# A change to a kernel

A Trainium2 kernel in raw Bass. Each change is traced through the code before it is run; then its result is given, and at the end why.

## The inputs

From the reference program:

~~~python
D_MODEL = 1024
BATCH = 1
SEQ = 256
DEPTH = 1
ATT_HEADS = 8
ATT_HEAD_DIM = 64
ATT_QK_WIDTH = ATT_HEADS * 2 * ATT_HEAD_DIM
ATT_V_WIDTH = ATT_HEADS * 2 * ATT_HEAD_DIM
BLOCK_Q = 128
SSM_WIDTH = 512
SSM_GROUP = 16
SSM_GROUPS = SSM_WIDTH // SSM_GROUP
SSM_STATE = 64
DT_MIN = 0.001
DT_MAX = 0.1
N_BRANCH = 2
IN_WIDTH = 2 * ATT_QK_WIDTH + ATT_V_WIDTH + SSM_WIDTH + N_BRANCH * D_MODEL
N_GROUPS = 4
EXPERTS_PER_GROUP = 8
N_EXPERTS = N_GROUPS * EXPERTS_PER_GROUP
EXPERT_FF = 256
TOP_K_INNER = 2
PLE_DIM = 256
EPS = 1e-6
kernel_name = 'hybrid_s5_diffattn_hiermoe_ple'
~~~

The reference program's inputs, by name, type and shape:

~~~text
x: float32 [1, 256, 1024]
p: float32 [1, 1, 256, 256]
attn_norm_g: float32 [1, 1024]
w_in: float32 [1, 1024, 5632]
b_gate: float32 [1, 2048]
q_norm_g: float32 [1, 2, 64]
k_norm_g: float32 [1, 2, 64]
lam_qk: float32 [1, 4, 64]
subln_g: float32 [1, 128]
w_attn_up: float32 [1, 1024, 1024]
ssm_lam_re: float32 [1, 32, 64]
ssm_lam_im: float32 [1, 32, 64]
ssm_log_step: float32 [1, 32]
ssm_b_re: float32 [1, 32, 64, 16]
ssm_b_im: float32 [1, 32, 64, 16]
ssm_c_re: float32 [1, 32, 16, 64]
ssm_c_im: float32 [1, 32, 16, 64]
ssm_d: float32 [1, 32, 16]
w_glu: float32 [1, 512, 512]
b_glu: float32 [1, 512]
w_ssm_up: float32 [1, 512, 1024]
w_out: float32 [1, 1024, 1024]
ffn_norm_g: float32 [1, 1024]
w_router_group: float32 [1, 1024, 4]
b_router_group: float32 [1, 4]
w_router_expert: float32 [1, 4, 1024, 8]
b_router_expert: float32 [1, 4, 8]
w_exp_gate: float32 [1, 4, 8, 1024, 256]
w_exp_up: float32 [1, 4, 8, 1024, 256]
w_exp_down: float32 [1, 4, 8, 256, 1024]
ple_norm_g: float32 [1, 1024]
w_ple_gate: float32 [1, 1024, 1024]
w_ple: float32 [1, 256, 1024]
~~~

## The kernel

This version passes the check below. Parts that the changes do not touch are left out, as marked.

~~~python
from contextlib import ExitStack
import math
import numpy as np
import concourse.bass as bass
from concourse import mybir
F32 = mybir.dt.float32
F32R = mybir.dt.float32r
I32 = mybir.dt.int32
ALU = mybir.AluOpType
ACT = mybir.ActivationFunctionType
AX = mybir.AxisListType.X
P = 128
S = 256
T = S // P
D = 1024
KC = D // P
HEADS = 8
DH = 64
SSMW = 512
SG = 32
NST = 64
SH = 16
ST = SG * NST // P
HALF = 128
LEVELS = 7
NG = 4
NE = 8
FF = 256
EPS = 1e-6
LAM_INIT = 0.8 - 0.6 * math.exp(-0.3 * 0)
SCALE = DH ** -0.5
NEG = -1e30
GELU_C = 2.0 * math.sqrt(2.0 / math.pi)
ROUND = 1.5 * 2.0 ** 23
# ... lines 35 to 37 left out
NRAW = 8
NSPL = 4
AHEAD = 3
PIECE = 2048
P_U = 0
P_QKV = 2
P_G = 14
P_GLU = P_G + 6
P_UP = 23
P_AT = 25
P_WO = 29
P_PLE = 33
N_PRE = 34
PER_BLOCK = 3 * NE
TILE_AT = {6 + j: j for j in range(ST)}
YT_AT = {k + 3: j for k, j in TILE_AT.items()}
HALF_PIECES = 2 * (P_G - P_QKV)
QN_AT = {4 * i + 4: i for i in range(4)}
QT_AT = {4 * i + 8 + h: (i, h) for i in range(4) for h in range(2)}
G_U, G_Q, G_K, G_V, G_G, G_GLU, G_UP, G_AT, G_WO, G_PLE = 0, 1, 3, 5, (7, 8, 9, 11), 10, 12, 14, 16, 18
C_BG, C_LR, C_LI, C_BGLU, C_D, C_SUB, C_QG, C_KG, C_LS = 0, 16, 32, 48, 52, 56, 57, 58, 64
def moe_order():
    order = [("g", 0, 0), ("g", 0, 1)]
    for e in range(NE):
        if e + 1 < NE:
            order += [("g", e + 1, 0), ("g", e + 1, 1)]
        order.append(("d", e, 0))
    return order
MOE = moe_order()
class Steps:
    def __init__(self, eng, sem):
        self.eng, self.sem, self.n, self.base = eng, sem, 0, 0
    def add(self, ins):
        ins.then_inc(self.sem, 1)
        self.n += 1
        return ins
    def wait(self):
        self.eng.wait_ge(self.sem, self.base + self.n)
    def do(self, ins):
        self.add(ins)
        self.wait()
def build(nc, a, out):
    ctx = ExitStack()
    with ctx:
        def sb(name, shape, dt=F32, stack=None):
            return (stack or ctx).enter_context(nc.sbuf_tensor(name, shape, dt))
        def sem(name):
            return ctx.enter_context(nc.semaphore(name))
# ... lines 86 to 117 left out
        ohc = sb("ohc", [P, T, 8])
        wl8 = sb("wl8", [P, T, NE + 1])
        wc = sb("wc", [P, NE + 1])
        cnt = sb("cnt", [P, 8])
        plan = sb("plan", [P, 2], I32)
# ... lines 123 to 167 left out
        yl = sb("yl", [P, D], F32R, stack=p3)
        pm = sb("pm", [P, T, P], F32R, stack=p3)
        pT = sb("pT", [P, S], F32R, stack=p3)
        sg = sb("sg", [P, FF], stack=p3)
# ... lines 172 to 183 left out
        def psum(name, shape):
            return ctx.enter_context(nc.psum_tensor(name, shape, F32))
        pj = psum("pj", [P, 2, 1024])
        sc = psum("sc", [P, 2, 512])
        tp = psum("tp", [P, 512])
        ov = psum("ov", [P, 512])
        xt_banks0 = [pj[:, k // 2, 512 * (k % 2):512 * (k % 2) + 512] for k in range(4)]
        xt_banks = [sc[:, 0, :], sc[:, 1, :], tp[:], ov[:]]
        raw_in = [sem(f"raw_in{i}") for i in range(NRAW)]
        hi_done = sem("hi_done")
# ... lines 194 to 254 left out
        m_ptp = sem("m_ptp")
        m_pt, m_wc = sem("m_pt"), sem("m_wc")
        m_sig, m_act = sem("m_sig"), sem("m_act")
        m_tp, m_ach, m_acl = sem("m_tp"), sem("m_ach"), sem("m_acl")
        m_yh, m_yl = sem("m_yh"), sem("m_yl")
        m_sc, m_add = sem("m_sc"), sem("m_add")
        wl_done = sem("wl_done")
# ... lines 262 to 268 left out
        def level(i, part):
            L = 2 ** i
            c, s = (pw[:, r, i, :].unsqueeze(2).to_broadcast([P, ST, L]) for r in range(2))
            return L, c, s, ptab[:, 0, :, 0:L], ptab[:, 1, :, 0:L], ptab[:, part, :, L:2 * L]
        def full(eng, G):
            eng.wait_ge(piece_used, last_piece[G] + 1)
        def read_count(G):
            return G // 2 + 2
        w_in = a["w_in"][0].rearrange("(p h c) n -> h p c n", h=2, c=4)
        def cols(w, c0):
            return [w[h, :, :, c0:c0 + 512] for h in range(2)]
# ... lines 280 to 294 left out
        pre += [half for pair in zip(cols(wo_w, 0), cols(wo_w, 512)) for half in pair] + [pl_w]
        assert len(pre) == N_PRE
        ple = cols(pg_w, 0) + cols(pg_w, 512)
        wg_e = a["w_exp_gate"][0].rearrange("n e (p h c) f -> (n e) h p (c f)", h=2, c=4)
# ... lines 299 to 304 left out
        def _(sp):
            def load(i, halves, b=0):
                if i >= NRAW:
                    sp.wait_ge(piece_used, b * PER_BLOCK + (i - NRAW + 1))
                for dst, src in halves(raw[:, i % NRAW, :]):
                    sp.dma_start(dst, src).then_inc(raw_in[i % NRAW], 16)
            def plain(src):
                k = src.shape[1]
                def halves(slot):
                    d = slot.rearrange("p (c n) -> p c n", c=k)
                    return [(d[:, 0:k // 2], src[:, 0:k // 2]), (d[:, k // 2:], src[:, k // 2:])]
                return halves
            for t in range(T):
                sp.dma_start(xin[:, t], xd[:, t]).then_inc(x_in, 16)
            for n in range(N_PRE):
                load(n, plain(pre[n]))
                if n == 0:
# ... lines 322 to 332 left out
            def block_loads(b, group):
                for i, (kind, e, h) in enumerate(MOE):
                    ex = group * NE + e
                    def halves(slot):
                        d = slot.rearrange("p (w n) -> p w n", w=2)
                        if kind == "g":
                            return [(d[:, w], m[bass.ds(ex, 1), h].rearrange("a p n -> (a p) n"))
                                    for w, m in enumerate((wg_e, wu_e))]
                        s = wd_e[bass.ds(ex, 1)].rearrange("a p (w n) -> (a p) w n", w=2)
                        return [(d[:, w], s[:, w]) for w in range(2)]
                    load(N_PRE + i, halves, b)
            with sp.Fori(0, NG) as b:
                block_loads(b, b)
            sp.wait_ge(plan_done, 1)
            nb = sp.value_load(plan[0:1, 0:1], min_val=NG, max_val=NG + 1)
            gx = sp.value_load(plan[0:1, 1:2], min_val=0, max_val=NG - 1)
            with sp.If(nb > NG):
                block_loads(NG, gx)
            for j in range(4):
                load(N_PRE + j, plain(ple[j]), nb)
            for i in range(2):
                sp.wait_ge(o_ready, i + 1)
# ... lines 355 to 357 left out
        def _(pool):
# ... lines 359 to 375 left out
            def inv_root(ap, width, dim, done):
                st.do(g.tensor_scalar(ap, ap, 1.0 / dim, EPS, ALU.mult, ALU.add))
                g.tensor_tensor(ap, ap, half_c[:, 0:width], ALU.pow).then_inc(done, 1)
            pool.wait_ge(xsq, 1)
            inv_root(nrm[:, 0:2], 2, D, xrs)
            def rload(dst, src):
                pool.dma_start(dst, src).then_inc(router_in, 16)
# ... lines 383 to 401 left out
            def rotate_back(j):
                b = j % 2
                pool.wait_ge(scan_done, j + 1)
                if j >= 2:
                    pool.wait_ge(y_pe, j - 1)
                c, s = (ptab[:, i, j, :].unsqueeze(1).to_broadcast([P, 4, HALF]) for i in range(2))
                r4 = rr[:, b, :].rearrange("p (a t) -> p a t", a=4)
                st.add(g.tensor_tensor(so[:, b, :].rearrange("p (a t) -> p a t", a=4), r4, c, ALU.mult))
                st.do(g.tensor_tensor(pp2[:].rearrange("p (a t) -> p a t", a=4), r4, s, ALU.mult))
                g.tensor_tensor(so[:, b, 0:256], so[:, b, 0:256], pp2[:, 256:512], ALU.subtract)
                g.tensor_tensor(so[:, b, 256:512], so[:, b, 256:512], pp2[:, 0:256], ALU.add).then_inc(rot_done, 1)
                pool.wait_ge(rot_done, j + 1)
# ... lines 414 to 422 left out
            for i in (1, 2):
                pool.wait_ge(xsq, i + 1)
                inv_root(nrm[:, 2 * i:2 * i + 2], 2, D, xrs)
                if i == 1:
                    zeros = mask[:, 0:P]
                    for buf, done in ((yh, m_yh), (yl, m_yl)):
                        g.tensor_copy(buf[:].rearrange("p (c n) -> p c n", c=KC),
                                      zeros.unsqueeze(1).to_broadcast([P, KC, P])).then_inc(done, 1)
                    g.tensor_copy(pT[:].rearrange("p (t n) -> p t n", t=T),
                                  zeros.unsqueeze(1).to_broadcast([P, T, P])).then_inc(m_pt, 1)
        @block.scalar
        def _(act):
            e = nc.scalar
            st = Steps(act, act_step)
            def split_hi(i, b=0):
                act.wait_ge(raw_in[i % NRAW], b * (32 * PER_BLOCK // NRAW) + 32 * (i // NRAW + 1))
                if i >= NSPL:
                    act.wait_ge(piece_used, b * PER_BLOCK + (i - NSPL + 1))
                e.activation(whi[:, i % NSPL, :], raw[:, i % NRAW, :], ACT.Copy).then_inc(hi_done, 1)
# ... lines 442 to 455 left out
            def square_sums(dst, src, k, done):
                for t in range(T):
                    ins = e.activation(dst[:, t], src[:, t], ACT.Square, accum_out=nrm[:, k + t:k + t + 1])
                ins.then_inc(done, 1)
# ... lines 460 to 462 left out
            act.wait_ge(small_pe, 1)
            e.activation(col[:], ov[:, 0:80], ACT.Copy).then_inc(col_done, 1)
            act.wait_ge(col_done, 1)
            e.activation(subg[:], col[:, C_SUB:C_SUB + 1], ACT.Copy, scale=1.0 - LAM_INIT)
# ... lines 467 to 470 left out
            def chunks_hi(filled, banks, gain):
                for k, bank in enumerate(banks):
                    act.wait_ge(filled, k + 1)
                    for q in range(2):
                        c = 2 * k + q
                        e.activation(ah[:, c, :], bank[:, q * S:q * S + S], ACT.Copy,
                                     scale=gains[:, gain, c:c + 1]).then_inc(ah_done, 1)
# ... lines 478 to 483 left out
            act.wait_ge(pt_pe, 1)
            e.activation(pth[:], tp[:].rearrange("p (c s) -> p c s", c=2), ACT.Copy).then_inc(pth_done, 1)
            def u_evac():
                full(act, G_U)
                e.activation(uT[:].rearrange("p k s -> p (k s)"), pj[:, G_U % 2, :], ACT.Copy)\
                    .then_inc(pj_read[G_U % 2], 1)
            def qk_squares(i):
                full(act, G_Q + i)
                if i:
                    act.wait_ge(pj_read[(G_Q + i - 1) % 2], read_count(G_Q + i - 1))
                else:
                    act.wait_ge(bm_done, 1)
                for q in range(16):
                    ins = e.activation(qsq[:].rearrange("p t n -> p (t n)")[:, DH * q:DH * q + DH],
                                       pj[:, (G_Q + i) % 2, DH * q:DH * q + DH], ACT.Square,
                                       accum_out=nrm[:, 16 + q:17 + q])
                ins.then_inc(ssq_done, 1)
            def qk_norm(i):
                act.wait_ge(qk_rs, i + 1)
                if i:
                    act.wait_ge(qt_pe, 2 * i)
                src, dst = pj[:, (G_Q + i) % 2, :], qn[:].rearrange("p t n -> p (t n)")
                for q in range(16):
                    ins = e.activation(dst[:, DH * q:DH * q + DH], src[:, DH * q:DH * q + DH], ACT.Copy,
                                       scale=nrm[:, 16 + q:17 + q])
                ins.then_inc(pj_read[(G_Q + i) % 2], 1)
            def qt_evac(i, half):
                act.wait_ge(qt_pe, 2 * i + half + 1)
                h0 = 4 * (i % 2) + 2 * half
                gc = C_QG if i < 2 else C_KG
                e.activation((qT if i < 2 else kT)[:, h0:h0 + 2, :].rearrange("p h s -> p (h s)"), tp[:], ACT.Copy,
                             scale=col[:, gc:gc + 1]).then_inc(qt_done, 1)
            def v_evac(i):
                G = G_V + i
                full(act, G)
                e.activation(v[:, :, 512 * i:512 * i + 512], pj[:, G % 2, :].rearrange("p (t n) -> p t n", t=2),
                             ACT.Copy).then_inc(pj_read[G % 2], 1)
            def g_evac(i):
                G = G_G[i]
                full(act, G)
                for b in range(4):
                    ins = e.activation(gT[:, 4 * i + b, :], pj[:, G % 2, b * S:b * S + S], ACT.Identity,
                                       bias=col[:, C_BG + 4 * i + b:C_BG + 4 * i + b + 1])
                ins.then_inc(pj_read[G % 2], 1)
# ... lines 528 to 531 left out
            for n in range(P_QKV, P_G):
                split_hi(n + AHEAD)
                if n == P_QKV + 1:
                    act.wait_ge(b_pe, 1)
# ... lines 536 to 546 left out
            for j in range(HEADS + 3):
                if j < HEADS + 2:
                    split_hi(P_G + j + AHEAD)
                if j >= 3:
                    act.wait_ge(ot_pe, j - 2)
                    e.activation(oh[:, j - 3, :], tp[:, 0:S], ACT.Copy, scale=subg[:, 0:1]).then_inc(oh_done, 1)
                if j in (3, HEADS):
                    act.wait_ge(z_done, 1 if j == 3 else 2)
                    e.activation(zh[:], y[:], ACT.Copy).then_inc(z_hi, 1)
                if 1 <= j <= HEADS:
                    act.wait_ge(wt_pe, j)
                    e.activation(wT[:], tp[:, 0:384], ACT.Copy).then_inc(wt_done, 1)
                if j < HEADS:
                    act.wait_ge(max_done, j + 1)
# ... lines 561 to 571 left out
                if 1 <= j <= HEADS:
                    act.wait_ge(o_full, j)
                    if j >= 2:
                        act.wait_ge(o_done, j - 1)
                    for qb in range(2):
                        ins = e.activation(osq[:, qb], ov[:, qb * P:qb * P + P], ACT.Square, accum_out=oss[:, qb:qb + 1])
                    ins.then_inc(o_sq, 1)
                if j == HEADS:
                    act.wait_ge(pj_read[G_G[3] % 2], read_count(G_G[3]))
                    e.activation(gT[:, 8:16], gT[:, 8:16], ACT.Sigmoid).then_inc(g_sig, 1)
                    e.activation(gT[:, 0:8], gT[:, 0:8], ACT.Sigmoid).then_inc(g_sig, 1)
                if j == HEADS - 1:
                    full(act, G_GLU)
                    for b in range(4):
                        ins = e.activation(f8[:, b, :], pj[:, G_GLU % 2, b * S:b * S + S], ACT.Sigmoid,
                                           bias=col[:, C_BGLU + b:C_BGLU + b + 1])
                    ins.then_inc(pj_read[G_GLU % 2], 1)
            for n in range(P_UP + 1, N_PRE):
                split_hi(n + AHEAD)
                if n in (P_AT + 2, P_WO):
                    i = 0 if n < P_WO else 1
                    act.wait_ge(mix_done, i + 1)
                    e.activation(ah[:, 4 * i:4 * i + 4, :], gT[:, 4 * i:4 * i + 4, :], ACT.Copy).then_inc(ah_done, 1)
            act.wait_ge(pj_read[0], read_count(G_WO))
            act.wait_ge(pj_read[1], read_count(G_WO + 1))
            for k in (2, 3):
                act.wait_ge(xt_pe, 4 + k + 1)
                e.activation(f8[:, 2 * k:2 * k + 2].rearrange("p c s -> p (c s)"), xt_banks[k], ACT.Copy)\
                    .then_inc(f8_done, 1)
            square_sums(xn2, x1, 2, xsq)
            e.activation(xnh[:], x1[:], ACT.Copy).then_inc(xnh_done, 1)
            act.wait_ge(ple_pe, 1)
            e.activation(pp[:, 1, :], pj[:, (G_PLE + 1) % 2, :], ACT.Copy).then_inc(pj_read[(G_PLE + 1) % 2], 1)
            act.wait_ge(lg_in, 1)
            e.activation(rt[:, :, 48:52], rt[:, :, 44:48], ACT.Exp).then_inc(lg_exp, 1)
            act.wait_ge(lg_in, 2)
            e.activation(rt[:, :, 90:91], rt[:, :, 89:90], ACT.Exp).then_inc(lg_exp, 1)
            full(act, G_PLE)
            e.activation(pp[:, 0, :], pj[:, G_PLE % 2, :], ACT.Copy).then_inc(pj_read[G_PLE % 2], 1)
            def tokens_hi():
                e.activation(hgh[:], hgf, ACT.Copy).then_inc(m_hgh, 1)
            act.wait_ge(m_hgf, 1)
            tokens_hi()
            act.wait_ge(plan_done, 1)
            nb = act.value_load(plan[0:1, 0:1], min_val=NG, max_val=NG + 1)
            with act.Fori(0, nb) as b:
                def act_hi(x):
                    act.wait_ge(m_tp, b * NE + (x + 1))
                    e.activation(ach[:, x % 2], tp[:, 0:FF].rearrange("p (r n) -> p r n", r=2), ACT.Copy).then_inc(m_ach, 1)
                for i, (kind, x, h) in enumerate(MOE):
                    if kind == "g" and h == 1 and x >= 1:
                        act_hi(x - 1)
                    split_hi(N_PRE + i + AHEAD, b)
                    if i == 4:
                        act.wait_ge(m_ptp, b + 1)
                        act.wait_ge(m_sc, (b + 1) * T)
                        e.activation(pT[:], ov[:, 0:S], ACT.Copy).then_inc(m_pt, 1)
                    if kind == "g" and h == 1:
                        act.wait_ge(piece_used, b * PER_BLOCK + (N_PRE + i + 1))
                        if x == 0:
                            act.wait_ge(m_wc, b + 1)
                        e.activation(sg[:], pj[:, 0, 512 * (x % 2):512 * (x % 2) + FF], ACT.Sigmoid,
                                     scale=wc[:, NE:NE + 1])\
                            .then_inc(m_sig, 1)
                    if kind == "d" and x == NE - 2:
                        act_hi(NE - 1)
                        act.wait_ge(m_hgf, b + 2)
                        tokens_hi()
                act.wait_ge(piece_used, b * PER_BLOCK + (N_PRE + PER_BLOCK))
                e.activation(yh[:], sc[:].rearrange("p a n -> p (a n)"), ACT.Copy).then_inc(m_yh, 1)
            act.wait_ge(router_in, 16 * 9)
            act.wait_ge(m_add, (nb + 1) * T)
            chunks_hi(xt3, xt_banks, 2)
            split_hi(N_PRE + 3, nb)
            square_sums(xn2, x1, 4, xsq)
            act.wait_ge(xrs, 3)
            for i in range(2):
                act.wait_ge(piece_used, nb * PER_BLOCK + (N_PRE + 2 * i + 2))
                for t in range(T):
                    ins = e.activation(f8[:, 4 * i + 2 * t:4 * i + 2 * t + 2].rearrange("p c s -> p (c s)"),
                                       pj[:, i, 512 * t:512 * t + 512], ACT.Sigmoid, scale=nrm[:, 4 + t:5 + t])
                ins.then_inc(pl_sig, 1)
        @block.vector
        def _(dve):
            w = nc.vector
            st = Steps(dve, dve_step)
            def split_lo(i, b=0):
                dve.wait_ge(hi_done, b * PER_BLOCK + (i + 1))
                w.tensor_tensor(wlo[:, i % NRAW, :], raw[:, i % NRAW, :], whi[:, i % NSPL, :].bitcast(F32),
                                ALU.subtract).then_inc(lo_done, 1)
            dve.wait_ge(small_in, 160)
            w.tensor_copy(smt[64:80, :].rearrange("p (g s) -> p g s", g=2),
                          lst[64:80, :].unsqueeze(2).to_broadcast([16, 2, NST])).then_inc(ls_done, 1)
            dve.wait_ge(vec_in, 32)
            lq = lamq[:].rearrange("o (a b d) -> o a b d", a=2, b=2)
            lp = lamp[:].rearrange("o (a d) -> o a d", a=2)
            st.do(w.tensor_tensor(lp, lq[:, :, 0], lq[:, :, 1], ALU.mult))
            w.reduce_sum(lams[0:1, 0:2], lp, AX).then_inc(lam_row, 1)
            dve.wait_ge(xrs, 1)
            for t in range(T):
                ins = w.tensor_scalar(xn[:, t], xin[:, t], nrm[:, t:t + 1], None, ALU.mult)
            ins.then_inc(xnd, 1)
            split_lo(0)
            dve.wait_ge(lam_exp, 1)
            st.do(w.tensor_tensor(lams[0:1, 0:1], lams[0:1, 2:3], lams[0:1, 3:4], ALU.subtract))
            w.tensor_scalar(lams[0:1, 0:1], lams[0:1, 0:1], LAM_INIT, None, ALU.add).then_inc(lam_sum, 1)
            def chunks_lo(base, banks, gain, done):
                for k, bank in enumerate(banks):
                    dve.wait_ge(ah_done, base + 2 * k + 2)
                    for q in range(2):
                        c = 2 * k + q
                        ins = w.scalar_tensor_tensor(
                            out=al[:, c, :], in0=bank[:, q * S:q * S + S], scalar=gains[:, gain, c:c + 1],
                            in1=ah[:, c, :].bitcast(F32), op0=ALU.mult, op1=ALU.subtract)
                    if k % 2:
                        ins.then_inc(done[k // 2], 1)
            chunks_lo(0, xt_banks0, 0, pj_read)
            split_lo(1)
            def V(i):
                return ss[:, i, :]
            def tt_(o, x, z, op):
                return w.tensor_tensor(o, x, z, op)
# ... lines 694 to 705 left out
            w.tensor_scalar(V(6), V(6), -1.0, math.pi / 2, ALU.mult, ALU.add).then_inc(th_done, 1)
            split_lo(2)
            st.add(tt_(V(8), lr, lr, ALU.mult))
            st.do(tt_(V(9), li, li, ALU.mult))
# ... lines 710 to 723 left out
            w.tensor_copy(ini[:, 0:1], pw[:, 1, LEVELS, 0:1]).then_inc(pow_done, 1)
            split_lo(3)
            st.add(tt_(V(10), V(3), V(7), ALU.mult))
            st.do(tt_(V(11), V(3), V(5), ALU.mult))
# ... lines 728 to 738 left out
            def spread(col_):
                return col_.unsqueeze(2).to_broadcast([P, ST, SH])
# ... lines 741 to 750 left out
            dve.wait_ge(pth_done, 1)
            tt_(ptl[:], tp[:].rearrange("p (c s) -> p c s", c=2), pth[:].bitcast(F32), ALU.subtract)\
                .then_inc(ptl_done, 1)
            for i in range(LEVELS):
# ... lines 755 to 761 left out
                if i >= 3:
                    split_lo(P_QKV + i - 1)
            dve.wait_ge(im_done, LEVELS + 1)
            dve.wait_ge(c_pe, 1)
            for r, bank in enumerate((ov, tp)):
                src = bank[:].rearrange("p (j g h) -> p j g h", j=ST, g=2)
                dst = cm[:, r].rearrange("p j (g h) -> p j g h", g=2)
# ... lines 769 to 805 left out
            def y_evac(c):
                dve.wait_ge(y_pe, 4 * c + 4)
                dve.wait_ge(pj_read[G_U % 2], read_count(G_U))
                w.scalar_tensor_tensor(out=y[:, c, :], in0=uT[:, c, :], scalar=col[:, C_D + c:C_D + c + 1],
                                       in1=ov[:, 0:S], op0=ALU.mult, op1=ALU.add).then_inc(y_read, 1)
            for k in range(5, max(YT_AT) + 1):
                if k in TILE_AT:
                    scan_tile(TILE_AT[k])
                if YT_AT.get(k, 0) % 4 == 3:
                    y_evac(YT_AT[k] // 4)
                if k % 2 == 0 and 6 <= k < HALF_PIECES:
                    split_lo(P_QKV + k // 2 + AHEAD)
            yf, tf = y[:].rearrange("p k s -> p (k s)"), tt[:].rearrange("p a n -> p (a n)")
            def gelu_argument():
                dve.wait_ge(y_read, 4)
                st.do(tt_(tf, yf, yf, ALU.mult))
                st.do(w.tensor_scalar(tf, tf, 0.044715, 1.0, ALU.mult, ALU.add))
                tt_(tf, tf, yf, ALU.mult).then_inc(gelu_in, 1)
            def gelu_product():
                dve.wait_ge(gelu_sig, 1)
                tt_(yf, yf, tf, ALU.mult).then_inc(z_done, 1)
            for j in range(HEADS + 3):
                if j >= 3:
                    dve.wait_ge(oh_done, j - 2)
                    w.scalar_tensor_tensor(out=ol[:, j - 3, :], in0=tp[:, 0:S], scalar=subg[:, 0:1],
                                           in1=oh[:, j - 3, :].bitcast(F32), op0=ALU.mult, op1=ALU.subtract)\
                        .then_inc(ol_done, 1)
# ... lines 833 to 847 left out
                if j < HEADS + 2:
                    split_lo(P_G + j + AHEAD)
                if j < HEADS:
                    dve.wait_ge(e_done, j + 1)
# ... lines 852 to 865 left out
                if 1 <= j <= HEADS:
# ... lines 867 to 869 left out
                    for qb in range(2):
                        ins = w.tensor_scalar(on[:, qb, :], ov[:, qb * P:qb * P + P], oss[:, qb:qb + 1], None, ALU.mult)
                    ins.then_inc(o_done, 1)
                if j == 1:
# ... lines 874 to 877 left out
            def pair(i, G):
                full(dve, G)
                return pj[:, G % 2, :].rearrange("p (c s) -> p c s", c=4)
            for n in range(P_UP + 1, N_PRE):
                if n == P_PLE:
                    dve.wait_ge(xres_in, 16)
                    for i in range(2):
                        G = G_WO + i
# ... lines 886 to 889 left out
                    for k in range(2):
                        dve.wait_ge(xt_pe, 4 + k + 1)
                        w.tensor_copy(f8[:, 2 * k:2 * k + 2].rearrange("p c s -> p (c s)"), xt_banks[k])\
                            .then_inc(f8_done, 1)
                split_lo(n + AHEAD)
                if n in (P_UP + 1, P_UP + 2):
                    i = n - P_UP - 1
# ... lines 897 to 916 left out
            def R(k0, k1):
                return rt[:, :, k0:k1]
            def wide(k, n):
                return rt[:, :, k:k + 1].to_broadcast([P, T, n])
            logits = ov[:, 0:128].rearrange("p (t n) -> p t n", t=T)[:, :, 0:36]
            for t in range(T):
                st.add(w.scalar_tensor_tensor(out=rt[:, t, 0:36], in0=logits[:, t, :], scalar=nrm[:, 2 + t:3 + t],
# ... lines 924 to 927 left out
            def first_max(vals, k_max, n, dst):
                st.do(tt_(dst, vals, wide(k_max, n), ALU.is_equal))
                st.do(tt_(dst, dst, desc[:, 0:n].unsqueeze(1).to_broadcast([P, T, n]), ALU.mult))
                st.do(w.reduce_max(R(37, 38), dst, AX))
                return tt_(dst, dst, wide(37, n), ALU.is_equal)
# ... lines 933 to 937 left out
            dve.wait_ge(rank_pe, 1)
            ranks = ov[:, 128:136].rearrange("p (t n) -> p t n", t=T)
            st.do(tt_(R(40, 44), ranks, R(56, 60), ALU.mult))
            st.add(w.tensor_scalar(cnt[:, 0:4], ov[:, 136:140], float(P), None, ALU.is_gt))
            st.do(w.reduce_sum(R(95, 96), R(40, 44), AX))
            st.add(w.tensor_copy(slotc[:, :, 0:NG], wide(95, NG)))
# ... lines 944 to 951 left out
            def one_hot(b):
                for t in range(T):
                    ins = w.tensor_scalar(pm[:, t, :], iota[:], slotc[:, t, bass.ds(b, 1)], ohc[:, t, bass.ds(b, 1)],
                                          ALU.is_equal, ALU.mult)
                ins.then_inc(m_pm, 1)
            def tokens_scaled():
                tt_(hgf, pj[:, 1, :].rearrange("p (c s) -> p c s", c=KC),
                    gains[:, 1, :].unsqueeze(2).to_broadcast([P, KC, P]), ALU.mult).then_inc(m_hgf, 1)
            def tokens_lo():
                tt_(hgl[:], hgf, hgh[:].bitcast(F32), ALU.subtract).then_inc(m_hgl, 1)
            one_hot(0)
            le = R(4, 36).rearrange("p t (n e) -> p t n e", n=NG)
            prod = R(96, 128).rearrange("p t (n e) -> p t n e", n=NG)
            st.do(tt_(prod, le, R(56, 60).unsqueeze(3).to_broadcast([P, T, NG, NE]), ALU.mult))
            st.do(w.reduce_sum(R(60, 68), prod.rearrange("p t n e -> p t e n"), AX))
            st.do(w.reduce_max(R(68, 69), R(60, 68), AX))
            st.do(first_max(R(60, 68), 68, NE, R(72, 80)))
            st.do(w.scalar_tensor_tensor(out=R(60, 68), in0=R(72, 80), scalar=NEG, in1=R(60, 68),
                                         op0=ALU.mult, op1=ALU.add))
            st.do(w.reduce_max(R(69, 70), R(60, 68), AX))
            st.do(first_max(R(60, 68), 69, NE, R(80, 88)))
            tt_(R(89, 90), R(69, 70), R(68, 69), ALU.subtract).then_inc(lg_in, 1)
            dve.wait_ge(lg_exp, 2)
            st.do(w.reduce_sum(R(52, 53), R(48, 52), AX))
            st.add(w.reciprocal(R(53, 54), R(52, 53)))
            st.do(w.tensor_scalar(R(91, 92), R(90, 91), 1.0, None, ALU.add))
            st.do(w.reciprocal(R(92, 93), R(91, 92)))
            st.do(tt_(R(93, 94), R(92, 93), R(53, 54), ALU.mult))
            for t in range(T):
                r = nrm[:, 2 + t:3 + t]
                st.add(w.tensor_scalar(rt[:, t, 93:94], rt[:, t, 93:94], r, r, ALU.mult, ALU.mult))
            st.add(w.tensor_copy(wl8[:, :, NE:NE + 1], nrm[:, 2:4].unsqueeze(2)))
            st.wait()
            st.do(tt_(R(94, 95), R(93, 94), R(90, 91), ALU.mult))
            for t in range(T):
                st.add(w.tensor_scalar(wl8[:, t, 0:NE], rt[:, t, 72:80], rt[:, t, 93:94], None, ALU.mult))
            st.wait()
            for t in range(T):
                ins = w.scalar_tensor_tensor(out=wl8[:, t, 0:NE], in0=rt[:, t, 80:88], scalar=rt[:, t, 94:95],
                                             in1=wl8[:, t, 0:NE], op0=ALU.mult, op1=ALU.add)
            ins.then_inc(wl_done, 1)
            dve.wait_ge(m_gat, 1)
            tokens_scaled()
            dve.wait_ge(m_hgh, 1)
            tokens_lo()
            nb = dve.value_load(plan[0:1, 0:1], min_val=NG, max_val=NG + 1)
            with dve.Fori(0, nb) as b:
                def act_lo(x):
                    dve.wait_ge(m_ach, b * NE + (x + 1))
                    tt_(acl[:, x % 2], tp[:, 0:FF].rearrange("p (r n) -> p r n", r=2), ach[:, x % 2].bitcast(F32), ALU.subtract)\
                        .then_inc(m_acl, 1)
                def tokens_added(t, base, pair=1):
                    dve.wait_ge(m_sc, base + (t + 1))
                    tt_(x1[:, t, :], x1[:, t, :], pj[:, pair, :], ALU.add).then_inc(m_add, 1)
                for i, (kind, x, h) in enumerate(MOE):
                    if kind == "g" and h == 1 and x >= 1:
                        act_lo(x - 1)
                    if i in (2, 4):
                        tokens_added(i // 2 - 1, b * T)
                    split_lo(N_PRE + i + AHEAD, b)
                    if i == 0:
                        dve.wait_ge(m_ptp, b + 1)
                        w.tensor_copy(wc[:], tp[:, 400:400 + NE + 1]).then_inc(m_wc, 1)
                    if i == 12:
                        one_hot(b + 1)
                    if i == 18:
                        dve.wait_ge(m_gat, b + 2)
                        tokens_scaled()
                    if kind == "g" and h == 1:
                        if x == 0:
                            dve.wait_ge(m_wc, b + 1)
                        gu = pj[:, 0, 512 * (x % 2):512 * (x % 2) + 512]
                        dve.wait_ge(m_sig, b * NE + (x + 1))
                        w.scalar_tensor_tensor(out=a1[:], in0=gu[:, 0:FF], scalar=wc[:, x:x + 1], in1=sg[:],
                                               op0=ALU.mult, op1=ALU.mult).then_inc(moe_step, 1)
                        dve.wait_ge(moe_step, b * NE + (x + 1))
                        tt_(ac[:, x % 2, :], a1[:], gu[:, FF:2 * FF], ALU.mult).then_inc(m_act, 1)
                    if kind == "d" and x == NE - 2:
                        act_lo(NE - 1)
                        dve.wait_ge(m_hgh, b + 2)
                        tokens_lo()
                dve.wait_ge(m_yh, b + 2)
                tt_(yl[:], sc[:].rearrange("p a n -> p (a n)"), yh[:].bitcast(F32), ALU.subtract).then_inc(m_yl, 1)
            for t in range(T):
                tokens_added(t, nb * T, t)
            chunks_lo(10, xt_banks, 2, [al_done, al_done])
            split_lo(N_PRE + 3, nb)
            for i in range(2):
                dve.wait_ge(pl_sig, i + 1)
                sgm = f8[:, 4 * i:4 * i + 4].rearrange("p c s -> p (c s)").rearrange("p (t n) -> p t n", t=T)
                st.do(tt_(sgm, sgm, pp[:, :, 512 * i:512 * i + 512], ALU.mult))
                xs = x1[:, :, 512 * i:512 * i + 512]
                tt_(xs, xs, sgm, ALU.add).then_inc(o_ready, 1)
        @block.tensor
        def _(pe):
            m = nc.tensor
            def mm3(o, lh, ll, rh, rl, start, stop):
                m.matmul(o, lh, rh, start=start, stop=False, skip_group_check=True)
                m.matmul(o, lh, rl, start=False, stop=False, skip_group_check=True)
                return m.matmul(o, ll, rh, start=False, stop=stop, skip_group_check=True)
            def split(i):
                return [t.rearrange("p (c n) -> p c n", c=4) for t in parts(i)]
            def parts(i):
                return whi[:, i % NSPL, :], wlo[:, i % NRAW, :]
            def ready(i, b=0):
                pe.wait_ge(lo_done, b * PER_BLOCK + (i + 1))
            def pair_free(G):
                pe.wait_ge(pj_read[G % 2], read_count(G) - 1)
            def by_width(i, G, rhs, part, blocks, last):
                wh, wl = split(i)
                for blk in blocks:
                    o = pj[:, G % 2, blk * S:blk * S + S]
                    for c in range(4):
                        cg = 4 * part[0] + c
                        ins = mm3(o, wh[:, c, blk * P:blk * P + P], wl[:, c, blk * P:blk * P + P],
                                  rhs[0][:, cg, :], rhs[1][:, cg, :],
                                  start=(part[0] == 0 and c == 0 and blk % 2 == 0),
                                  stop=(part[0] == part[1] - 1 and c == 3))
                if last:
                    ins.then_inc(piece_used, 1)
                return ins
            def by_token(o, i, t, part, b=0):
                wh, wl = split(i)
                for c in range(4):
                    cg = 4 * part[0] + c
                    ins = mm3(o, ah[:, cg, t * P:t * P + P], al[:, cg, t * P:t * P + P], wh[:, c, :], wl[:, c, :],
                                start=(part[0] == 0 and c == 0), stop=(part[0] == part[1] - 1 and c == 3))
                return ins
            pe.wait_ge(consts, 8)
            pe.wait_ge(small_in, 160)
            pe.wait_ge(ls_done, 1)
            m.transpose(ov[:, 0:80], smt[:], ident[0:80, 0:80]).then_inc(small_pe, 1)
            def transposes(src, banks, done):
                for k, bank in enumerate(banks):
                    for q in range(2):
                        for t in range(T):
                            ins = m.transpose(bank[:, q * S + t * P:q * S + t * P + P], src[:, t, 2 * k + q::KC],
                                              ident[:])
                    ins.then_inc(done, 1)
# ... lines 1091 to 1093 left out
            for c in range(2):
                for t in range(T):
                    ins = m.transpose(tp[:, c * S + t * P:c * S + t * P + P], pst[:, t, c::2], ident[:])
            ins.then_inc(pt_pe, 1)
            for h in range(2):
# ... lines 1099 to 1103 left out
            def b_and_c_transposed():
# ... lines 1105 to 1111 left out
                pe.wait_ge(ptl_done, 1)
                for r, bank in enumerate((ov, tp)):
                    for k in range(4):
                        ins = m.transpose(bank[:, k * P:k * P + P], cst[:, r, k, :], ident[:])
                ins.then_inc(c_pe, 1)
            def lambda_spread():
                pe.wait_ge(lam_sum, 1)
                pe.wait_ge(bT_done, 2)
                m.matmul(sc[:, 1, 0:1], ones[0:1, :], lams[0:1, 0:1], start=True, stop=True).then_inc(lam_pe, 1)
            def state_inputs(j):
                b, q, k = j % 2, 32 * (j % 4), j // 4
                if j == 0:
                    pe.wait_ge(pj_read[G_U % 2], read_count(G_U))
                if j == 1:
                    pe.wait_ge(lam_done, 1)
                if j >= 2:
                    pe.wait_ge(bu_read, j - 1)
                for r in range(2):
                    ins = m.matmul(sc[:, b, r * S:r * S + S], bT[q:q + 32, r, k, :], uT[q:q + 32, k, :],
                                   start=True, stop=True)
                ins.then_inc(bu_full, 1)
            def state_outputs(j):
                b, q, k = j % 2, 32 * (j % 4), j // 4
                if j == 0:
                    pe.wait_ge(cm_done, 1)
                elif j % 4 == 0:
                    pe.wait_ge(y_read, k)
                pe.wait_ge(rot_done, j + 1)
                for r in range(2):
                    ins = m.matmul(ov[q:q + 32, 0:S], cm[:, r, j, :], so[:, b, r * S:r * S + S],
                                   start=(r == 0), stop=(r == 1), skip_group_check=True)
                ins.then_inc(y_pe, 1)
            def qk_transposes(i, half):
                pe.wait_ge(pj_read[(G_Q + i) % 2], read_count(G_Q + i))
                if 2 * i + half:
                    pe.wait_ge(qt_done, 2 * i + half)
                for q in range(2):
                    for t in range(T):
                        hd = (2 * half + q) * P
                        ins = m.transpose(tp[:, q * S + t * P:q * S + t * P + P], qn[:, t, hd:hd + P], ident[:])
                ins.then_inc(qt_pe, 1)
            for n in range(P_QKV, P_G):
                G = G_Q + (n - P_QKV) // 2
# ... lines 1155 to 1174 left out
            def scores(h):
                if h == 0:
                    pe.wait_ge(qt_done, 8)
                    pe.wait_ge(bu_read, ST)
                else:
                    pe.wait_ge(max_done, h)
                for mp in range(2):
                    r = slice(DH * mp, DH * mp + DH)
                    m.matmul(sc[:, mp, 0:P], qT[r, h, 0:P], kT[r, h, 0:P], start=True, stop=True)
                    ins = m.matmul(sc[:, mp, P:3 * P], qT[r, h, P:S], kT[r, h, :], start=True, stop=True)
                ins.then_inc(s_full, 1)
            def weights_transposed(h):
                pe.wait_ge(w_done, h + 1)
                if h >= 2:
                    pe.wait_ge(ol_done, h - 1)
                for q in range(3):
                    ins = m.transpose(tp[:, q * P:q * P + P], ww[:, q * P:q * P + P], ident[:])
                ins.then_inc(wt_pe, 1)
            def values(h):
                pe.wait_ge(wt_done, h + 1)
                if h == 0:
                    pe.wait_ge(y_read, 4)
                    pe.wait_ge(pj_read[G_V % 2], read_count(G_V))
                    pe.wait_ge(pj_read[(G_V + 1) % 2], read_count(G_V + 1))
                else:
                    pe.wait_ge(o_done, h)
                e = slice(P * h, P * h + P)
                m.matmul(ov[:, 0:P], wT[:, 0:P], v[:, 0, e], start=True, stop=True)
                m.matmul(ov[:, P:2 * P], wT[:, P:2 * P], v[:, 0, e], start=True, stop=False)
                m.matmul(ov[:, P:2 * P], wT[:, 2 * P:3 * P], v[:, 1, e], start=False, stop=True).then_inc(o_full, 1)
            def outputs_transposed(h):
                pe.wait_ge(o_done, h + 1)
                if h == HEADS - 1:
                    pe.wait_ge(ol_done, h)
                for t in range(T):
                    ins = m.transpose(tp[:, t * P:t * P + P], on[:, t, :], ident[:])
                ins.then_inc(ot_pe, 1)
            for j in range(HEADS + 2):
# ... lines 1213 to 1238 left out
            for n in range(P_AT, P_WO):
                G = G_AT + (n - P_AT) // 2
# ... lines 1241 to 1254 left out
                pe.wait_ge(pj_read[i], read_count(G_WO))
            transposes(x1, xt_banks, xt_pe)
            def embedding(t):
                wh, wl_ = (part.rearrange("p (c n) -> p c n", c=2) for part in parts(P_PLE))
                for q in range(2):
                    for c in range(2):
                        ins = mm3(pj[:, (G_PLE + t) % 2, 512 * q:512 * q + 512],
                                  pth[:, c, t * P:t * P + P], ptl[:, c, t * P:t * P + P],
                                  wh[:, c, 512 * q:512 * q + 512], wl_[:, c, 512 * q:512 * q + 512],
                                  start=(c == 0), stop=(c == 1))
                return ins
            ready(P_PLE)
            embedding(1).then_inc(ple_pe, 1)
            pe.wait_ge(f8_done, 4)
            pe.wait_ge(wr_done, 1)
            for t in range(T):
                for c in range(KC):
                    ins = m.matmul(ov[:, 64 * t:64 * t + 36], f8[:, c, t * P:t * P + P], wr[:, c, :],
                                   start=(c == 0), stop=(c == KC - 1))
            ins.then_inc(lg_pe, 1)
            embedding(0).then_inc(piece_used, 1)
            pe.wait_ge(grp_done, 1)
            g0, g1 = rt[:, 0, 56:60], rt[:, 1, 56:60]
            m.matmul(ov[:, 128:132], upper[:], g0, start=True, stop=True)
            m.matmul(ov[:, 132:136], ones[:], g0, start=True, stop=False)
            m.matmul(ov[:, 132:136], upper[:], g1, start=False, stop=True)
            m.matmul(ov[:, 136:140], ones[:], g0, start=True, stop=False)
            m.matmul(ov[:, 136:140], ones[:], g1, start=False, stop=True).then_inc(rank_pe, 1)
            def gather():
                for c in range(KC):
                    o = pj[:, 1, c * P:c * P + P]
                    for t in range(T):
                        m.matmul(o, xnh[:, t, c::KC], pm[:, t, :], start=(t == 0), stop=False)
                        ins = m.matmul(o, xnl[:, t, c::KC], pm[:, t, :], start=False, stop=(t == T - 1))
                ins.then_inc(m_gat, 1)
            pe.wait_ge(xnh_done, 1)
            pe.wait_ge(xnl_done, 1)
            pe.wait_ge(m_pm, 1)
            pe.wait_ge(pj_read[(G_PLE + 1) % 2], read_count(G_PLE + 1))
            gather()
            pe.wait_ge(wl_done, 1)
            pe.wait_ge(pj_read[G_PLE % 2], read_count(G_PLE))
            pe.wait_ge(plan_done, 1)
            nb = pe.value_load(plan[0:1, 0:1], min_val=NG, max_val=NG + 1)
            def scatter(t, pair=1):
                for q in range(2):
                    o = pj[:, pair, 512 * q:512 * q + 512]
                    m.matmul(o, pT[:, t * P:t * P + P], yh[:, 512 * q:512 * q + 512], start=True, stop=False)
                    ins = m.matmul(o, pT[:, t * P:t * P + P], yl[:, 512 * q:512 * q + 512],
                                   start=False, stop=True)
                ins.then_inc(m_sc, 1)
            pe.wait_ge(m_yh, 1)
            with pe.Fori(0, nb) as b:
                pe.wait_ge(m_pt, b + 1)
                for t in range(T):
                    m.transpose(ov[:, t * P:t * P + P], pm[:, t, :].bitcast(F32), ident[:])
                for t in range(T):
                    ins = m.matmul(tp[:, 400:400 + NE + 1], pm[:, t, :].bitcast(F32), wl8[:, t, :],
                                   start=(t == 0), stop=(t == T - 1))
                ins.then_inc(m_ptp, 1)
                def act_transposes(x):
                    pe.wait_ge(m_act, b * NE + (x + 1))
                    if x == 0:
                        pe.wait_ge(m_wc, b + 1)
                    for r in range(2):
                        ins = m.transpose(tp[:, r * P:r * P + P], ac[:, x % 2, r::2], ident[:])
                    ins.then_inc(m_tp, 1)
                for i, (kind, x, h) in enumerate(MOE):
                    ready(N_PRE + i, b)
                    if kind == "g":
                        if i == 0:
                            pe.wait_ge(m_hgl, b + 1)
                        wh, wl_ = (t.rearrange("p (w c n) -> p w c n", w=2, c=4) for t in parts(N_PRE + i))
                        o = pj[:, 0, 512 * (x % 2):512 * (x % 2) + 512].rearrange("p (w n) -> p w n", w=2)
                        for c in range(4):
                            ins = mm3(o, hgh[:, 4 * h + c, :], hgl[:, 4 * h + c, :], wh[:, :, c, :], wl_[:, :, c, :],
                                      start=(h == 0 and c == 0), stop=(h == 1 and c == 3))
                        ins.then_inc(piece_used, 1)
                        if h == 0 and x >= 1:
                            act_transposes(x - 1)
                    else:
                        wh, wl_ = (t.rearrange("p (c n) -> p c n", c=2) for t in parts(N_PRE + i))
                        pe.wait_ge(m_acl, b * NE + (x + 1))
                        for q in range(2):
                            for c in range(2):
                                ins = mm3(sc[:, q, :], ach[:, x % 2, c, :], acl[:, x % 2, c, :],
                                          wh[:, c, 512 * q:512 * q + 512], wl_[:, c, 512 * q:512 * q + 512],
                                          start=(x == 0 and c == 0), stop=(x == NE - 1 and c == 1))
                            if q == 0 and x == NE - 2:
                                act_transposes(NE - 1)
                        ins.then_inc(piece_used, 1)
                    if i == 1:
                        pe.wait_ge(m_yl, b + 1)
                        pe.wait_ge(m_hgf, b + 1)
                        scatter(0)
                    if i == 3:
                        pe.wait_ge(m_add, b * T + 1)
                        scatter(1)
                    if i == 14:
                        pe.wait_ge(m_pm, b + 2)
                        pe.wait_ge(m_add, (b + 1) * T)
                        gather()
            pe.wait_ge(m_yl, nb + 1)
            pe.wait_ge(m_pt, nb + 1)
            pe.wait_ge(m_hgf, nb + 1)
            for t in range(T):
                scatter(t, t)
            pe.wait_ge(m_add, (nb + 1) * T)
            transposes(x1, xt_banks, xt3)
            for j in range(4):
                ready(N_PRE + j, nb)
                if j < 2:
                    pe.wait_ge(al_done, 3 + j)
                for t in range(T):
                    ins = by_token(pj[:, j // 2, 512 * t:512 * t + 512], N_PRE + j, t, (j % 2, 2))
                ins.then_inc(piece_used, 1)
_INS = ['x', 'p', 'attn_norm_g', 'w_in', 'b_gate', 'q_norm_g', 'k_norm_g', 'lam_qk', 'subln_g', 'w_attn_up',
        'ssm_lam_re', 'ssm_lam_im', 'ssm_log_step', 'ssm_b_re', 'ssm_b_im', 'ssm_c_re', 'ssm_c_im', 'ssm_d',
        'w_glu', 'b_glu', 'w_ssm_up', 'w_out', 'ffn_norm_g', 'w_router_group', 'b_router_group',
        'w_router_expert', 'b_router_expert', 'w_exp_gate', 'w_exp_up', 'w_exp_down',
        'ple_norm_g', 'w_ple_gate', 'w_ple']
def kernel(**inputs):
    import numpy as _np
    import concourse.bacc as _bacc
    from concourse import mybir as _mybir
    from concourse.bass_utils import run_bass_kernel_spmd as _run
    nc = _bacc.Bacc("TRN2", target_bir_lowering=False, num_devices=1)
    arrays, args = {}, {}
    for name in _INS:
        arr = _np.ascontiguousarray(inputs[name])
        arrays[f"in_{name}_dram"] = arr
        args[name] = nc.dram_tensor(f"in_{name}_dram", arr.shape, _mybir.dt.from_np(arr.dtype),
                                    kind="ExternalInput").ap()
    out = nc.dram_tensor("out_0_dram", (1, S, D), _mybir.dt.float32, kind="ExternalOutput").ap()
    build(nc, args, out)
    r = _run(nc, [arrays], core_ids=[0])
    return r.results[0]["out_0_dram"]
~~~

## The check

Each version is built for the chip and then run in the instruction-level simulator with its race detector on. The run must end, and the outputs must be finite and agree with the reference within bounds. A version can fail by a data race, a semaphore race, a deadlock, NaN or inf, wrong values, a read of memory that it has not written, or a refusal by the build. The simulator fills memory that was never written with NaN and refuses most reads of bytes that still belong to an earlier tile.

## Change 1, to the kernel above

~~~diff
--- before.py
+++ after.py
@@ -621,6 +621,8 @@
                 for i, (kind, x, h) in enumerate(MOE):
                     if kind == "g" and h == 1 and x >= 1:
                         act_hi(x - 1)
+                    if kind == "d" and x == NE - 1:
+                        act_hi(x)
                     split_hi(N_PRE + i + AHEAD, b)
                     if i == 4:
                         act.wait_ge(m_ptp, b + 1)
@@ -634,7 +636,6 @@
                                      scale=wc[:, NE:NE + 1])\
                             .then_inc(m_sig, 1)
                     if kind == "d" and x == NE - 2:
-                        act_hi(NE - 1)
                         act.wait_ge(m_hgf, b + 2)
                         tokens_hi()
                 act.wait_ge(piece_used, b * PER_BLOCK + (N_PRE + PER_BLOCK))
@@ -1006,12 +1007,16 @@
                 for i, (kind, x, h) in enumerate(MOE):
                     if kind == "g" and h == 1 and x >= 1:
                         act_lo(x - 1)
+                    if kind == "d" and x == NE - 1:
+                        act_lo(x)
                     if i in (2, 4):
                         tokens_added(i // 2 - 1, b * T)
-                    split_lo(N_PRE + i + AHEAD, b)
+                    last = kind == "g" and h == 1 and x == NE - 1
+                    if not last:
+                        split_lo(N_PRE + i + AHEAD, b)
                     if i == 0:
                         dve.wait_ge(m_ptp, b + 1)
-                        w.tensor_copy(wc[:], tp[:, 400:400 + NE + 1]).then_inc(m_wc, 1)
+                        w.tensor_copy(wc[:], ov[:, 400:400 + NE + 1]).then_inc(m_wc, 1)
                     if i == 12:
                         one_hot(b + 1)
                     if i == 18:
@@ -1026,8 +1031,9 @@
                                                op0=ALU.mult, op1=ALU.mult).then_inc(moe_step, 1)
                         dve.wait_ge(moe_step, b * NE + (x + 1))
                         tt_(ac[:, x % 2, :], a1[:], gu[:, FF:2 * FF], ALU.mult).then_inc(m_act, 1)
+                    if last:
+                        split_lo(N_PRE + i + AHEAD, b)
                     if kind == "d" and x == NE - 2:
-                        act_lo(NE - 1)
                         dve.wait_ge(m_hgh, b + 2)
                         tokens_lo()
                 dve.wait_ge(m_yh, b + 2)
@@ -1303,15 +1309,17 @@
                     ins = m.matmul(o, pT[:, t * P:t * P + P], yl[:, 512 * q:512 * q + 512],
                                    start=False, stop=True)
                 ins.then_inc(m_sc, 1)
-            pe.wait_ge(m_yh, 1)
-            with pe.Fori(0, nb) as b:
-                pe.wait_ge(m_pt, b + 1)
+            def slots_to_tokens():
                 for t in range(T):
                     m.transpose(ov[:, t * P:t * P + P], pm[:, t, :].bitcast(F32), ident[:])
                 for t in range(T):
-                    ins = m.matmul(tp[:, 400:400 + NE + 1], pm[:, t, :].bitcast(F32), wl8[:, t, :],
+                    ins = m.matmul(ov[:, 400:400 + NE + 1], pm[:, t, :].bitcast(F32), wl8[:, t, :],
                                    start=(t == 0), stop=(t == T - 1))
                 ins.then_inc(m_ptp, 1)
+            slots_to_tokens()
+            pe.wait_ge(m_yh, 1)
+            pe.wait_ge(m_pt, 1)
+            with pe.Fori(0, nb) as b:
                 def act_transposes(x):
                     pe.wait_ge(m_act, b * NE + (x + 1))
                     if x == 0:
@@ -1334,14 +1342,16 @@
                             act_transposes(x - 1)
                     else:
                         wh, wl_ = (t.rearrange("p (c n) -> p c n", c=2) for t in parts(N_PRE + i))
+                        if x == NE - 1:
+                            act_transposes(x)
+                            pe.wait_ge(m_pt, b + 2)
+                            slots_to_tokens()
                         pe.wait_ge(m_acl, b * NE + (x + 1))
                         for q in range(2):
                             for c in range(2):
                                 ins = mm3(sc[:, q, :], ach[:, x % 2, c, :], acl[:, x % 2, c, :],
                                           wh[:, c, 512 * q:512 * q + 512], wl_[:, c, 512 * q:512 * q + 512],
                                           start=(x == 0 and c == 0), stop=(x == NE - 1 and c == 1))
-                            if q == 0 and x == NE - 2:
-                                act_transposes(NE - 1)
                         ins.then_inc(piece_used, 1)
                     if i == 1:
                         pe.wait_ge(m_yl, b + 1)
~~~

### Trace

1. The hunks, in order.
 - ACT: `act_hi(NE - 1)` leaves piece 22 (`d`, x=6) and is issued at the head of piece 23 (`d`, x=7). Touches `tp`, `ach[:,1]`, `m_tp`, `m_ach`.
 - DVE: `act_lo(7)` moves likewise (`tp`, `acl[:,1]`, `m_acl`). At piece 21 `split_lo` follows the `ac` product. `wc` is now read from `ov[:,400:409]`.
 - PE: `slots_to_tokens()` writes `ov[:,0:256]` and `ov[:,400:409]`, once before the loop and once in piece 23 of each trip, after `m_pt >= b+2`. The waits on `m_yh` and `m_pt >= 1` stand between the first call and the loop.
 - PE: `act_transposes(7)` moves from inside piece 22 to the head of piece 23.

2. The order of `MOE`: 0 g0,0; 1 g0,1; 2 g1,0; 3 g1,1; 4 d0; 5 g2,0; up to 20 g7,0; 21 g7,1; 22 d6; 23 d7. `PER_BLOCK` is 24, which agrees.

3. Does the first `slots_to_tokens()` find its operands and a free bank? `pm` is complete: PE has waited `m_pm >= 1`. `wl8` is complete at `wl_done`, also waited. The last printed readers of `ov` before it are the DVE logit, rank and count reads, all issued before `one_hot(0)`, with `st.do` waits after the rank reads; `m_pm` comes from that later `one_hot`. ACT's earlier read of `ov` as the fourth transpose bank is covered by `f8_done >= 4`. Lines 944 to 951 are left out and nothing is assumed of them, though the increment of `wl_done` lies later still on DVE. The call does not touch `pT`, so running ahead of `m_pt >= 1` costs nothing; the scatter at piece 1 still has that wait before it.

4. Do two groups in one bank spoil each other? Bytes 0 to 1023 hold the transposes and bytes 1600 to 1635 the weights, all in one 2 KiB bank. The Trainium skill's PSUM page says the first matmul of a group clears the written bits of the bank, not the data. The transposes are complete before `start=(t == 0)` at 400, and t=1 follows t=0 directly with nothing between, so the sum adds correctly. The `ov[:,0:256]` data stays.

5. Can ACT and DVE read bank `ov` together, which that page calls a collision? In trip b DVE reads `ov[:,400:409]` at piece 0 and increments `m_wc` to b+1. ACT reads `ov[:,0:S]` at piece 4, but at piece 1 it has executed `act.wait_ge(m_wc, b + 1)`. The reads are ordered.

6. Can the second call overwrite `ov` before both reads? Trip 0: pool gives `m_pt`=1; ACT's piece 4 copy gives 2; PE at piece 23 waits for 2. DVE's read is covered by `m_wc >= 1` in `act_transposes(0)`. A middle trip b=2 waits `m_pt >= 4`: pool's one plus ACT's three. The last trip nb-1 waits nb+1, also reached at its piece 4. ACT's first increment cannot precede pool's, since ACT needs `m_sc >= 2`, and the scatters come after PE's `m_pt >= 1`.

7. Does the call in trip b use the next block's `pm`? DVE writes `one_hot(b+1)` at piece 12; PE waits `m_pm >= b+2` at piece 14, before piece 23. The call raises `m_ptp` to b+2. DVE at piece 0 of trip b+1 waits exactly b+2, then reads the new `wc`. Its `one_hot(b+2)` at piece 12 comes after that wait, so the transposes have read `pm`; the gather's reads are covered by `m_gat >= b+2` at piece 18. In the last trip the call transforms a block nobody consumes; its `pm` is written, as the gather there also needs it.

8. Is `wc` overwritten under a reader? ACT's last read of the old `wc` is the sigmoid of x=7; DVE waited `m_sig >= b*8+8` before its own product, and that product was waited through `moe_step`. The write at piece 0 of the next trip follows both.

9. Does anything read `pT` wrongly? ACT writes it at piece 4 after `m_sc >= (b+1)*2`, so both scatters of the previous block are finished. The final scatters use `pT` of block nb-1, after `m_pt >= nb+1`. The extra call alters `ov` only. The later `transposes(x1, xt_banks, xt3)` rewrites `ov` from PE again, whose matmuls run in program order.

10. Does the moved half of x=7 deadlock? Piece 21: ACT runs `act_hi(6)`, the split of piece 24, waits for piece 21 to be used, and sigmoid. DVE runs `act_lo(6)`, waits `m_sig`=8 (in trip 0), makes `ac`, raises `m_act` to 8, then splits piece 24. ACT's sigmoid needs PE to finish piece 21, whose low half was split at DVE piece 18, so postponing piece 24 blocks nothing.
 Piece 22: PE needs `m_acl >= 7`, given at DVE piece 21. ACT's split of piece 25 needs pieces through 21 used. `m_hgf >= 2` comes from DVE piece 18, fed by PE's gather at 14.
 Piece 23: PE's `ready` needs the low split issued at DVE piece 20. `act_transposes(7)` needs `m_act` 8, present. ACT waits `m_tp >= 8`, copies, raises `m_ach`; DVE subtracts, raises `m_acl` to 8; PE proceeds. ACT's split of piece 26 needs piece 22 used, already issued ahead of these transposes. No cycle forms.

11. `act_hi(7)` formerly stood ahead of `tokens_hi`. Does `hgh` lose a guard against PE's reads? The last read is the matmul of piece 21. ACT at its piece 21 waits `piece_used >= b*24 + N_PRE + 22`, covering exactly that piece, and `tokens_hi` follows. `tokens_lo` writes `hgl` after `m_sig` and `m_hgh`, which are behind the same wait. The guard survives.

12. `tp` and the slots: `act_transposes(7)` overwrites x=6 in `tp` after PE's `m_acl >= b*8+7` at piece 22, which covers ACT's copy and DVE's subtraction. `ach[:,1]` and `acl[:,1]` were last read by d5 at piece 19, before the transposes behind `m_tp`. The next write of `tp` is x=0 of the next trip, past `m_acl >= b*8+8`. ACT and DVE read `tp` one after the other through `m_ach`.

13. Does removing the loop-head `m_pt` wait expose `sc` or `yh`? `sc` is rewritten at piece 4, after `m_yl >= b+1` at piece 1. `yh` is rewritten only after all 24 pieces are used, which follows both scatters. Both hold.

14. Operands are legal: DVE reads fp32 PSUM at column 400, ending at 409 of 512, and the matmul output stays in one bank. No SBUF grows. The riskiest access is PE's rewrite of `ov` at piece 23, closed by `pe.wait_ge(m_pt, b + 2)` together with `m_wc` in `act_transposes(0)`. No fault was found; the forecast is a pass.

Verdict before the run: it passes the check (chance of passing: 91 in 100).

### Result

The version passed the check.

## Why change 1 passed

A near version failed with a data race:

~~~text
PsumBankConflict: PSUM bank conflict (core 0): Activation READ(tp) and the earlier PE WRITE(tp) both use PSUM bank 6, partitions 0-31, and nothing orders them: the earlier instruction is PE instruction #1863 and engine Activation is only synchronized with PE instructions through #1859.
Prior Instruction I-4938 :  PE Matmult out=[dt.float32@tp_set+400:[[512, 128], [1, 9]]] in=[dt.float32@wl8_set+9:[[18, 128], [1, 9]], dt.float32@pm_set+128:[[256, 128], [1, 128]]] start_tensor_calc=False stop_tensor_calc=True tile_size=(128, 128) tile_position=(0, 0)  update:S[m_ptp]++1
[cut]
~~~

From that version to this one:

~~~diff
--- before.py
+++ after.py
@@ -1017,5 +1017,5 @@
                     if i == 0:
                         dve.wait_ge(m_ptp, b + 1)
-                        w.tensor_copy(wc[:], tp[:, 400:400 + NE + 1]).then_inc(m_wc, 1)
+                        w.tensor_copy(wc[:], ov[:, 400:400 + NE + 1]).then_inc(m_wc, 1)
                     if i == 12:
                         one_hot(b + 1)
@@ -1314,5 +1314,5 @@
                     m.transpose(ov[:, t * P:t * P + P], pm[:, t, :].bitcast(F32), ident[:])
                 for t in range(T):
-                    ins = m.matmul(tp[:, 400:400 + NE + 1], pm[:, t, :].bitcast(F32), wl8[:, t, :],
+                    ins = m.matmul(ov[:, 400:400 + NE + 1], pm[:, t, :].bitcast(F32), wl8[:, t, :],
                                    start=(t == 0), stop=(t == T - 1))
                 ins.then_inc(m_ptp, 1)
~~~

The exposed place is piece 23. `act_transposes(x)` fills `tp[:, 0:256]` and raises `m_tp`. PE then runs `slots_to_tokens()` before its wait on `m_acl`, while ACT's `act_hi(7)` may still be reading `tp`. In this version that call writes only `ov`: two transposes, then two matmuls into `ov[:, 400:400 + NE + 1]`.

The near version sent those matmuls to `tp`. Its message names PE #1863, a write at `tp_set+400` reading `wl8_set+9` (t=1), with Activation synchronised only through #1859. The call's two transposes and two matmuls, counted back from #1863, are #1860 to #1863, so #1859 is likely the transpose that raises `m_tp`, and the reader likely `act_hi(7)`; the Activation instruction is cut. The columns differ, but the bank is one. The rule is in the message, and the Trainium skill's PSUM page agrees: two engines on one bank and quadrant must be ordered.

In the earlier passing kernel the matmul into `tp` stood at the loop head, after piece 23's `pe.wait_ge(m_acl, b * NE + (x + 1))`, which follows the reads of x=7.

`ov` is safe at the new call: `pe.wait_ge(m_pt, b + 2)` follows ACT's read, and `m_wc`, awaited in `act_transposes(0)`, follows DVE's read.

On a chip. No chip run of this version is shown, and a pass in the simulator leaves that open.

The trace in hindsight. The forecast was right. Steps 5, 6 and 12 decided it: the two `ov` readers are ordered with each other, PE's rewrite of `ov` waits for both, and `tp` is next written in the loop only past `m_acl >= b*8+8`. Step 12 closes the near version's hazard, though it does not say that this rests on the weights going to `ov`; step 14 ranked the `ov` rewrite as riskier. Step 3 left lines 944 to 951 open and guessed nothing. The result settles, for the simulator only, the doubts about collisions on `ov` and a stall at piece 23.

To carry over. When a PE block is moved between a signalled PSUM write and the wait for its readers, check every bank the block writes against those readers by bank, not by column. Here an unrelated small matmul in the same bank was enough to make the conflict.
